# A change to a kernel

A Trainium2 kernel in Tile. Each change is traced through the code before it is run; then its result is given, and at the end why.

## The inputs

From the reference program:

~~~python
D_MODEL = 1024
BATCH = 1
SEQ = 256
DEPTH = 1
N_META = 16
DN_HEADS = 4
DN_HEAD_DIM = 128
DN_WIDTH = DN_HEADS * DN_HEAD_DIM
DN_CONV = 4
DN_CHUNK = 64
SB_HEADS = 8
SB_HEAD_DIM = 64
SB_WIDTH = SB_HEADS * SB_HEAD_DIM
SB_BLOCK = 128
N_BRANCH = 2
IN_COLS = 4 * DN_WIDTH + 2 * DN_HEADS + 3 * SB_WIDTH + N_BRANCH * D_MODEL
SPLIT_POINTS = [3 * DN_WIDTH, 4 * DN_WIDTH, 4 * DN_WIDTH + DN_HEADS, 4 * DN_WIDTH + 2 * DN_HEADS,
                4 * DN_WIDTH + 2 * DN_HEADS + 3 * SB_WIDTH]
COL_DN_V0 = 2 * DN_WIDTH
COL_SB_V0 = 4 * DN_WIDTH + 2 * DN_HEADS + 2 * SB_WIDTH
N_GROUPS = 4
EXPERTS_PER_GROUP = 8
TOP_K_IN_GROUP = 2
EXPERT_FF = 256
DEEPNORM_ALPHA = (2.0 * DEPTH) ** 0.25
DEEPNORM_BETA = (8.0 * DEPTH) ** -0.25
LN_EPS = 1e-5
RMS_EPS = 1e-6
kernel_name = "hybrid_gdn_stickbreak_hiermoe_block"
~~~

## The kernel

This version passes the check below. Parts that the changes do not touch are left out, as marked.

~~~python
from contextlib import ExitStack
import concourse.bass as bass
import concourse.tile as tile
from concourse import mybir
from concourse._compat import with_exitstack
F32 = mybir.dt.float32
F32R = mybir.dt.float32r
BF16 = mybir.dt.bfloat16
I32 = mybir.dt.int32
U32 = mybir.dt.uint32
AF = mybir.ActivationFunctionType
ALU = mybir.AluOpType
AX = mybir.AxisListType
PSUM = bass.MemoryType.PSUM
P = 128
D = 1024
KT = 8
NM = 16
NT = 256
L = NM + NT
HD = 4
HS = 8
NG = 4
EG = 8
NE = NG * EG
FF = 256
CAP = 64
NSLOT = 2 * NT
EXU = 11
EXL = 2
EXD = 2
NB = 4
ND = 2
POOLQ = (7, 9, 11, 13, 15)
WB = 3
WR = 3
DVE_SUB = (6, 8, 10)
OVJ = 13
NW1 = 10
NW2 = 12
LN_EPS = 1e-5
RMS_EPS = 1e-6
ALPHA = 2.0 ** 0.25
NEG = -1.0e30
def f32(ap):
    return ap.bitcast(F32)
def bc(ap, shape):
    return ap.broadcast_to(shape)
def weave(fill, *chains):
    done = [0.0] * len(chains)
    live = [True] * len(chains)
    for _ in fill:
        for i, (g, n) in enumerate(chains):
            done[i] += n
            while live[i] and done[i] >= 1.0:
                done[i] -= 1.0
                live[i] = next(g, "end") != "end"
def drain(g):
    for _ in g:
        pass
@with_exitstack
def block_kernel(ctx: ExitStack, tc: tile.TileContext, io, out, dbg=None):
    nc = tc.nc
    V, A, G, T, S = nc.vector, nc.scalar, nc.gpsimd, nc.tensor, nc.sync
    ctx.enter_context(tc.manual_schedule(engines={mybir.EngineType.Pool}))
    A.preload_act_table_set("silu_and_others")
    const = ctx.enter_context(tc.tile_pool(name="const", bufs=1))
    psp_cm = tc.tile_pool(name="psp", bufs=1, space=PSUM)
    psp = psp_cm.__enter__()
    PB = {"acc": 2, "gd": 3, "sb": 3}
    def ps(tag, name):
        return psp.tile([P, 512], F32, tag=tag, bufs=PB[tag], name=name)
    def v4(t):
        return t.rearrange("p (h t) -> p h t", h=HD)
    late_cm = tc.tile_pool(name="late", bufs=1)
    lt = late_cm.__enter__()
    br_cm = tc.tile_pool(name="br", bufs=1)
    br = br_cm.__enter__()
    ht_cm = tc.tile_pool(name="ht", bufs=1)
    ht = ht_cm.__enter__()
    x0_cm = tc.tile_pool(name="x0", bufs=1)
    x0 = x0_cm.__enter__()
    xt = [x0.tile([P, D], F32, name=f"x{i}") for i in range(2)]
    xm = x0.tile([NM, D], F32, name="xm")
    rows = x0.tile([96, P], F32, name="rows")
# ... lines 86 to 93 left out
    NROW = 81
    wba = ht.tile([P, KT, 8], F32, name="wba")
    alog = ht.tile([P, HD], F32, name="alog")
    dtb = ht.tile([P, HD], F32, name="dtb")
    ident = const.tile([P, P], F32, name="ident")
    G.memset(ident, 0.0)
    G.affine_select(ident, ident, pattern=[[-1, P]], compare_op=ALU.not_equal, fill=1.0, base=0, channel_multiplier=1)
    one1 = const.tile([P, 1], F32, name="one1")
    V.memset(one1, 1.0)
    half = ht.tile([P, HD], F32, name="half")
    V.memset(half, 0.5)
    mhalf = const.tile([P, HD], F32, name="mhalf")
    V.memset(mhalf, -0.5)
    le = ht.tile([P, P], F32, name="le")
    G.memset(le, 1.0)
    G.affine_select(le, le, pattern=[[1, P]], compare_op=ALU.is_ge, fill=0.0, base=0, channel_multiplier=-1)
    gt = ht.tile([P, P], F32, name="gt")
    G.memset(gt, 1.0)
    G.affine_select(gt, gt, pattern=[[-1, P]], compare_op=ALU.is_gt, fill=0.0, base=0, channel_multiplier=1)
    ones = ht.tile([P, P], F32, name="ones")
    G.memset(ones, 1.0)
    def same(t, b, n):
        t = t.rearrange("p (r j) -> p r j", j=b)
        G.affine_select(t, t, pattern=[[-b, n // b], [0, b]], compare_op=ALU.is_ge, fill=0.0, base=0, channel_multiplier=1)
        G.affine_select(t, t, pattern=[[b, n // b], [0, b]], compare_op=ALU.is_ge, fill=0.0, base=b - 1, channel_multiplier=-1)
    lem = ht.tile([64, 64], F32, name="lem")
    G.tensor_copy(lem, le[:64, :64])
    same(lem, 16, 64)
    gtm = ht.tile([64, 64], F32, name="gtm")
    G.tensor_copy(gtm, gt[:64, :64])
    same(gtm, 16, 64)
    def norm_stats(xa, n, name):
        st = const.tile([P, 2, 6], F32, name=f"st_{name}", tag="st", bufs=3)
        for i in range(2):
            V.bn_stats(st[:n, i, :], xa[:n, i * 512:(i + 1) * 512])
        return row_stats(st, n, name)
    def row_stats(st, n, name):
        mv = const.tile([P, 2], F32, name=f"mv_{name}", tag="mv", bufs=8)
        V.bn_aggr(mv[:n], st[:n])
        r = const.tile([P, 1], F32, name=f"rs_{name}", tag="rs", bufs=8)
        G.tensor_scalar(r[:n], mv[:n, 1:2], LN_EPS, None, op0=ALU.add)
        G.tensor_tensor(r[:n], r[:n], mhalf[:n, :1], op=ALU.pow)
        return mv, r
    warm = x0.tile([P, 512], F32, name="warm")
# ... lines 138 to 148 left out
    cols = const.tile([P, NROW], F32, name="cols")
    A.copy(cols, ptr[:, :NROW])
    gcol = lambda k: cols[:, k:k + 1]
    bcol = lambda k: cols[:, 8 + k:9 + k]
# ... lines 153 to 155 left out
    hTh = ht.tile([P, KT, L], F32R, name="hTh")
    hTl = ht.tile([P, KT, L], F32R, name="hTl")
    for k in range(KT):
        pt = ps("gd" if k % 2 else "sb", f"pt{k}")
        for xa, n, c0 in ((xt[0], P, NM), (xm, NM, 0), (xt[1], P, NM + P)):
            T.transpose(pt[:, c0:c0 + n], xa[:n, k * P:(k + 1) * P], ident[:n, :n])
        hf = x0.tile([P, L], F32, name=f"hf{k}", tag="hf", bufs=3)
        if k % 4:
            A.activation(hf, pt[:, :L], AF.Identity, bias=bcol(k), scale=gcol(k))
            V.tensor_copy(hTh[:, k, :], hf)
        else:
            V.tensor_scalar(hf, pt[:, :L], gcol(k), bcol(k), op0=ALU.mult, op1=ALU.add)
            A.copy(hTh[:, k, :], hf)
        V.tensor_sub(hTl[:, k, :], hf, f32(hTh[:, k, :]))
    x0_cm.__exit__(None, None, None)
    gs_cm = tc.tile_pool(name="gs", bufs=1, reuse_waits="tile")
    mx = gs_cm.__enter__()
    def load_split(src, name, pool=None, bufs=WB, sub=None):
        a, b = src.shape[1:]
        raw, wh, wl = (
            pl_.tile([P, 1024], dt, name=f"{n}_{name}", tag=n, bufs=bf).rearrange("p (a b) -> p a b", a=a)
            for n, dt, pl_, bf in (("wr", F32, lt, WR), ("wh", F32R, pool or lt, bufs), ("wl", F32R, pool or lt, bufs)))
        S.dma_start(raw, src)
        A.copy(wh, raw)
        (sub or V).tensor_sub(wl, raw, f32(wh))
        return wh, wl
    def mm3(pt, lh, ll, rh, rl, first, last):
        T.matmul(pt, lh, rh, start=first, stop=False)
        T.matmul(pt, lh, rl, start=False, stop=False)
        T.matmul(pt, ll, rh, start=False, stop=last)
    w_in = io["w_in"].rearrange("(k p) c -> p k c", p=P)
    todo, split = [], []
    def columns(c0, n, n0, use):
        todo.extend((c0 + j * P, n0, use, j) for j in range(n // P))
    def project(n):
        for _ in range(n):
            i = project.i
            while len(split) < min(i + WB, len(todo)):
                c = todo[len(split)][0]
                split.append(load_split(w_in[:, :, c:c + P], f"in{c}", sub=V if len(split) in DVE_SUB else G))
            c, n0, use, j = todo[i]
            wh, wl = split[i]
            pt = ps("sb" if i % 2 and i < 16 else "acc", f"pj{c}")
            for k in range(KT):
                mm3(pt[:, n0:L], wh[:, k, :], wl[:, k, :], hTh[:, k, n0:], hTl[:, k, n0:], k == 0, k == KT - 1)
            use(pt, j)
            project.i += 1
            yield
    project.i = 0
    hsel = ht.tile([64, HD], F32, name="hsel")
    lt_ = ht.tile([P, P], F32, name="lt_")
    ltm = ht.tile([64, 64], F32, name="ltm")
    idb = const.tile([P, P], BF16, name="idb")
    ltb = const.tile([P, P], BF16, name="ltb")
    negu = ht.tile([P, P], BF16, name="negu")
    negm = ht.tile([P, P], BF16, name="negm")
    off = {b: ht.tile([P, P], F32, name=f"off{b}") for b in (4, 8, 16, 32, 64, 128)}
    n2 = ht.tile([P, P], F32, name="n2")
    def masks():
        G.memset(hsel, 1.0)
        G.affine_select(hsel, hsel, pattern=[[-16, HD]], compare_op=ALU.is_ge, fill=0.0, base=0, channel_multiplier=1)
        G.affine_select(hsel, hsel, pattern=[[16, HD]], compare_op=ALU.is_ge, fill=0.0, base=15, channel_multiplier=-1)
# ... lines 218 to 223 left out
        G.tensor_scalar(negu, gt, NEG, None, op0=ALU.mult)
# ... lines 225 to 235 left out
        G.affine_select(n2, n2, pattern=[[-1, P]], compare_op=ALU.not_equal, fill=1.0, base=0, channel_multiplier=1)
        yield
    qkv = mx.tile([P, 12, L], F32, name="qkv")
# ... lines 239 to 241 left out
    def conv_use(r):
        def use(pt, j):
            y = qkv[:, r + j, :]
            A.activation(y, pt[:, :L], AF.Identity, scale=ccol(3, r + j))
            for s in (1, 2, 3):
                V.scalar_tensor_tensor(y[:, s:], pt[:, :L - s], ccol(3 - s, r + j), y[:, s:], op0=ALU.mult, op1=ALU.add)
            A.activation(y, y, AF.Silu)
        return use
    zT = mx.tile([P, 4, NT], F32, name="zT")
    def z_use(pt, j):
        A.activation(zT[:, j, :], pt[:, NM:L], AF.Sigmoid)
        V.scalar_tensor_tensor(zT[:, j, :], pt[:, NM:L], ngcol, zT[:, j, :], op0=ALU.mult, op1=ALU.mult)
    odT = [br.tile([P, HD, NT], F32R, name=f"od{n}") for n in "hl"]
    sqT = mx.tile([P, 4, NT], F32, name="sqT")
    skT = mx.tile([P, 4, L], F32, name="skT")
    sv = [mx.tile([P, 512], F32, name=f"sv{i}") for i in range(2)]
    svm = [mx.tile([64, 512], F32, name=f"svm{i}") for i in range(2)]
    for t in svm:
        V.memset(t, 0.0)
    osT = [br.tile([P, 4, NT], F32R, name=f"os{n}") for n in "hl"]
    N0, N1 = NM + P, NM + 2 * P
    wms = [mx.tile([P, 64], F32, name=f"wm{i}") for i in range(2)]
    for w in wms:
        V.memset(w, 0.0)
    def sq_use(pt, j):
        A.copy(sqT[:, j, :], pt[:, NM:L])
    def sk_use(pt, j):
        A.copy(skT[:, j, :], pt[:, :L])
    def sv_use(pt, j):
        t = mx.tile([P, L], F32, name=f"svT{j}", tag="svT", bufs=2)
        A.copy(t, pt[:, :L])
        pt2 = ps("sb", f"psv{j}")
        for i, (n, c0) in enumerate(((P, NM), (P, NM + P), (NM, 0))):
            T.transpose(pt2[:n, i * P:(i + 1) * P], t[:, c0:c0 + n], ident)
        cs = slice(j * P, (j + 1) * P)
        for i in range(2):
            A.copy(sv[i][:, cs], pt2[:, i * P:(i + 1) * P])
            A.copy(svm[i][32 * i:32 * i + NM, cs], pt2[:NM, 2 * P:3 * P])
    gate = br.tile([P, 16, NT], F32, name="gate")
    def gate_use(pt, j):
        A.activation(gate[:, j, :], pt[:, NM:L], AF.Sigmoid, bias=bgcol(j))
# ... lines 283 to 295 left out
    wbh = mx.tile([P, KT, 8], F32R, name="wbh")
    wbl = mx.tile([P, KT, 8], F32R, name="wbl")
# ... lines 298 to 302 left out
    baT = mx.tile([8, 64 + NT], F32, name="baT")
    A.copy(baT[:, 64:], pba[:8, NM:L])
    A.copy(baT[:, :64].rearrange("p (h t) -> p h t", h=HD), bc(pba[:8, None, :NM], [8, HD, NM]))
    pbt = ps("gd", "pbt")
    for c in range(2):
        T.transpose(pbt[:, c * 8:c * 8 + 8], baT[:, 64 + c * P:64 + (c + 1) * P], ident[:8, :8])
    T.transpose(pbt[:64, 16:24], baT[:, :64], ident[:8, :8])
    bb = mx.tile([P, 9], F32, name="bb")
    aa = mx.tile([P, 9], F32, name="aa")
# ... lines 312 to 316 left out
    jm = mx.tile([64, 2, HD], F32, name="jm")
# ... lines 318 to 322 left out
    gg = mx.tile([P, 9], F32, name="gg")
    beta = mx.tile([P, 9], F32, name="beta")
    dec = mx.tile([P, 3, 8], F32, name="dec")
    decm = mx.tile([64, 1], F32, name="decm")
    nedec = mx.tile([P, 8], F32, name="nedec")
# ... lines 328 to 330 left out
    def gating():
        xin = mx.tile([P, 3, 9], F32, name="xin")
# ... lines 333 to 336 left out
        je = mx.tile([64, HD], F32, name="je")
# ... lines 338 to 343 left out
        zz = mx.tile([P, 9], F32, name="zz")
# ... lines 345 to 347 left out
        z2 = mx.tile([P, 9], F32, name="z2")
        V.tensor_mul(z2, zz, zz)
        poly = mx.tile([P, 9], F32, name="poly")
# ... lines 351 to 353 left out
        V.scalar_tensor_tensor(poly, poly, 1.0, zz, op0=ALU.add, op1=ALU.mult)
        V.tensor_scalar_mul(poly, poly, 2.0)
        V.scalar_tensor_tensor(poly, aa, 0.0, poly, op0=ALU.max, op1=ALU.add)
# ... lines 357 to 365 left out
    def invert(n, nh, mtf, name, box):
        bufs = 1 if n == 64 else 2
        def pst(nm):
            return ps("gd", f"{nm}{name}")[:n, :nh * n].rearrange("p (h t) -> p h t", h=nh)
        def level(b):
            mb = mx.tile([n, nh, n], F32R, name=f"mb{b}{name}", tag=f"mb{n}", bufs=2 * bufs)
            G.tensor_tensor(mb, mtf, bc(off[b][:n, None, :n], [n, nh, n]), op=ALU.mult)
            return mb
        pT = mx.tile([n, nh, n], F32R, name=f"pT{name}", tag=f"pT{n}", bufs=bufs)
        pN = mx.tile([n, nh, n], F32R, name=f"pN{name}", tag=f"pN{n}", bufs=bufs)
        V.tensor_mul(pT, mtf, bc(n2[:n, None, :n], [n, nh, n]))
        p0 = pst("i0")
        for h in range(nh):
            T.transpose(p0[:, h, :], f32(pT[:, h, :]), ident[:n, :n])
        A.copy(pN, p0)
        mb = level(4)
        yield
        b, top = 4, 16 if n == 64 else P
        while b <= top:
            nxt = level(2 * b) if b < top else None
            px = pst(f"x{b}")
            for h in range(nh):
                T.matmul(px[:, h, :], mb[:, h, :], pN[:, h, :], start=True, stop=True)
            xo = mx.tile([n, nh, n], F32R, name=f"xo{b}{name}", tag=f"xo{n}", bufs=bufs)
            A.copy(xo, px)
            py = pst(f"y{b}")
            for h in range(nh):
# ... lines 393 to 404 left out
        xo = mx.tile([n, nh, n], F32R, name=f"xo{name}", tag=f"xo{n}", bufs=bufs)
# ... lines 406 to 409 left out
        tT = mx.tile([n, nh, n], F32, name=f"tT{name}", tag=f"mb{n}", bufs=2 * bufs)
# ... lines 411 to 414 left out
    def junk():
        return mx.tile([P, P], F32, name="junk", tag="junk", bufs=2)
    def meta(box):
        kTm = mx.tile([P, 64], F32, name="kTm")
        vTm = mx.tile([P, 64], F32, name="vTm")
# ... lines 420 to 422 left out
        ssm = mx.tile([64, 1], F32, name="ssm")
        A.activation(junk()[:64], pk[:64, :P], AF.Square, accum_out=ssm)
        vsm = mx.tile([64, 1], F32, name="vsm")
        V.tensor_scalar_add(ssm, ssm, RMS_EPS)
        G.tensor_tensor(vsm, ssm, half[:64, :1], op=ALU.pow)
        sm = mx.tile([64, 1], F32, name="sm")
        V.reciprocal(sm, ssm)
        V.tensor_mul(sm, sm, beta[:64, 8:9])
        vscm = mx.tile([64, P], F32, name="vscm")
        coefm = mx.tile([64, 1], F32, name="coefm")
        V.tensor_mul(coefm, sm, decm)
        coef4 = mx.tile([64, HD], F32, name="coef4")
        V.tensor_scalar(coef4, hsel, coefm, None, op0=ALU.mult)
        kdm = mx.tile([64, HD, P], F32, name="kdm")
# ... lines 437 to 439 left out
        am = mx.tile([64, 64], F32, name="am")
# ... lines 441 to 444 left out
        em = mx.tile([64, 64], F32, name="em")
        A.activation(em, pd[:64, :64], AF.Exp)
        V.tensor_mul(em, em, ltm)
        mtfm = mx.tile([64, 1, 64], F32, name="mtfm")
# ... lines 449 to 460 left out
        vpm = mx.tile([64, P], F32, name="vpm")
        A.copy(vpm, pv[:64, :P])
        pS = ps("gd", "pSm")
        for h in range(HD):
            T.matmul(pS[:, h * P:(h + 1) * P], kdm[:, h, :], vpm, start=True, stop=True)
        St = mx.tile([P, HD, P], F32, name="St0", tag="St", bufs=2)
        A.copy(St.rearrange("p h t -> p (h t)"), pS)
        box.append(St)
        yield
    def local(c, box):
        tok = slice(NM + c * P, NM + (c + 1) * P)
        Aall = mx.tile([P, HD, P], F32, name=f"Aall{c}", tag="gtmp", bufs=2)
# ... lines 473 to 475 left out
        for h in range(HD):
            T.matmul(pD[:, h, :], Aall[:, h, :], le, start=True, stop=False)
            T.matmul(pD[:, h, :], idb, negu, start=False, stop=True)
        E = mx.tile([P, HD, P], F32, name=f"E{c}", tag="E", bufs=2)
        A.activation(E, pD, AF.Exp)
        Es = mx.tile([P, HD, P], F32, name=f"Es{c}", tag="gtmp", bufs=2)
# ... lines 482 to 486 left out
        ssk = mx.tile([P, HD], F32, name=f"ssk{c}")
# ... lines 488 to 490 left out
        if c == 0:
            kd = mx.tile([P, HD, P], F32, name=f"kd{c}")
            V.tensor_mul(kd, pk, bc(esuf(c)[:, :, None], [P, HD, P]))
        V.tensor_scalar_add(ssk, ssk, RMS_EPS)
        s = mx.tile([P, HD], F32, name=f"s{c}")
        V.reciprocal(s, ssk[:, :HD])
        V.tensor_mul(s, s, beta[:, 4 * c:4 * c + 4])
        vs = mx.tile([P, HD], F32, name=f"vs{c}")
# ... lines 499 to 503 left out
        mtf = mx.tile([P, HD, P], F32, name=f"mtf{c}", tag="mtf", bufs=2)
# ... lines 505 to 515 left out
        rq = mx.tile([P, HD], F32, name=f"rq{c}")
        for h in range(HD):
            A.activation(junk(), pq[:, h, :], AF.Square, accum_out=rq[:, h:h + 1])
        V.tensor_scalar(rq, rq, RMS_EPS, float(P), op0=ALU.add, op1=ALU.mult)
        G.tensor_tensor(rq, rq, mhalf, op=ALU.pow)
# ... lines 521 to 524 left out
        vsc = mx.tile([P, HD, P], F32, name=f"vsc{c}", tag="vsc", bufs=2)
# ... lines 526 to 532 left out
    def scan_state(c, st, box):
# ... lines 534 to 545 left out
        vt = mx.tile([P, HD, P], F32, name=f"vt{c}", tag="vt", bufs=1)
# ... lines 547 to 551 left out
        o = mx.tile([P, HD, P], F32, name=f"o{c}", tag="gtmp", bufs=2)
        for h in range(HD):
            A.activation(o[:, h, :], pqS[:, h, :], AF.Copy, scale=edec(c)[:, h:h + 1])
        if c == 0:
# ... lines 556 to 558 left out
            Sn = mx.tile([P, HD, P], F32, name=f"St{c + 1}", tag="St", bufs=2)
# ... lines 560 to 567 left out
        sso = mx.tile([P, HD], F32, name=f"sso{c}")
# ... lines 569 to 573 left out
        G.tensor_tensor(sso, sso, mhalf, op=ALU.pow)
# ... lines 575 to 581 left out
        of = mx.tile([P, HD, P], F32, name=f"of{c}", tag="gtmp", bufs=2)
        V.tensor_mul(of, poT, zT[:, :, c * P:(c + 1) * P])
        A.copy(odT[0][:, :, c * P:(c + 1) * P], of)
        V.tensor_sub(odT[1][:, :, c * P:(c + 1) * P], of, f32(odT[0][:, :, c * P:(c + 1) * P]))
        if dbg and "odT" in dbg:
            S.dma_start(dbg["odT"][:, :, c * P:(c + 1) * P], of)
        yield
    def both(a, b):
        live = [a, b]
        while live:
            for g in list(live):
                if next(g, "end") == "end":
                    live.remove(g)
            yield
    def delta_net():
        st, boxes = [], ([], [])
        gating()
        yield
        m = meta(st)
        yield from both(both(local(0, boxes[0]), local(1, boxes[1])), m)
        for c in range(2):
            yield from scan_state(c, st, boxes[c])
    def stick_breaking():
        for j in range(4):
            po = ps("sb", f"po{j}")
            for e in range(2):
# ... lines 608 to 610 left out
                for c, (c0, n) in enumerate(((0, N0), (N0, N1))):
                    T.matmul(pz[:, c0:c0 + n], sqT[r, j, c * P:(c + 1) * P], skT[r, j, :n], start=True, stop=False)
                    T.matmul(pz[:, c0 + n - P:c0 + n], idb, negm, start=False, stop=True)
                sg = mx.tile([P, N0 + N1], F32, name=f"sg{h}", tag="sg", bufs=3)
                kp = mx.tile([P, N0 + N1], F32, name=f"kp{h}", tag="kp", bufs=2)
# ... lines 616 to 629 left out
                wT = mx.tile([P, 3, P], F32, name=f"wT{h}", tag="wT", bufs=2)
                A.copy(wT.rearrange("p a b -> p (a b)"), pw[:, :3 * P])
                wTm = mx.tile([64, P], F32, name=f"wTm{h}", tag="wTm", bufs=2)
                V.tensor_copy(wTm, pw[:64, 3 * P:4 * P])
                hc = slice(64 * h, 64 * h + 64)
                T.matmul(po[r, :P], sv[0][:, hc], wT[:, 0, :], start=True, stop=False)
                T.matmul(po[r, :P], svm[0][:, hc], wTm, start=False, stop=True)
                T.matmul(po[r, P:NT], sv[0][:, hc], wT[:, 1, :], start=True, stop=False)
                T.matmul(po[r, P:NT], sv[1][:, hc], wT[:, 2, :], start=False, stop=False)
                T.matmul(po[r, P:NT], svm[1][:, hc], wTm, start=False, stop=True)
                yield
            osf = mx.tile([P, NT], F32, name=f"osf{j}", tag="osf", bufs=2)
            A.copy(osf, po[:, :NT])
            A.copy(osT[0][:, j, :], osf)
            V.tensor_sub(osT[1][:, j, :], osf, f32(osT[0][:, j, :]))
            if dbg and "osT" in dbg:
# ... lines 646 to 658 left out
    ex_cm = tc.tile_pool(name="ex", bufs=1, side="right", reuse_waits="tile")
    ex = ctx.enter_context(ex_cm)
    raw = {}
    units = []
    def unit(name):
        i = (len(units) - EXU - EXD) % (EXU + EXL) if len(units) >= EXU + EXD else EXL
        units.append(name)
        return (mp if i < EXL else ex).tile([P, 2048], F32, name=name, tag="ru", bufs=EXL if i < EXL else EXU)
    def load_pair(j):
        gu = {}
        for e in (2 * j, 2 * j + 1):
            for c in range(2):
                t = gu[e, c] = unit(f"gu{e}{c}").rearrange("p (a k f) -> p a k f", a=2, k=4)
                for i, nm in enumerate(("expert_w_gate", "expert_w_up")):
                    S.dma_start(t[:, i], io[nm][e].rearrange("(p k) f -> p k f", k=KT)[:, 4 * c:4 * c + 4, :])
        for e in (2 * j, 2 * j + 1):
            dn_ = unit(f"dn{e}").rearrange("p (r d) -> p r d", r=2)
            S.dma_start(dn_, io["expert_w_down"][e].rearrange("(p r) d -> p r d", r=2))
            raw[e] = ([gu[e, 0], gu[e, 1]], dn_)
    def load_rows(a, b):
        t = unit(a).rearrange("p (a d) -> p a d", a=2)
        for i, nm in enumerate((a, b)):
            S.dma_start(t[:, i, :], io[nm].partition_broadcast(P))
        return t[:, 0, :], t[:, 1, :]
    tl_cm = tc.tile_pool(name="tl", bufs=1, side="right", reuse_waits="tile")
    tl = tl_cm.__enter__()
    mgT = [tl.tile([P, KT, NT], F32R, name=f"mg{n}") for n in "hl"]
    wr = tl.tile([P, KT, NG + NE], F32, name="wr")
    wrs = const.tile([P, KT, NG + NE], F32, name="wrs")
    wrg = tl.tile([P, KT, NG], F32, name="wrg")
    wre = tl.tile([P, NG, KT, EG], F32, name="wre")
    bias = const.tile([P, NG + NE], F32, name="bias")
    g1, b1 = (const.tile([P, KT], F32, name=f"{n}1") for n in "gb")
# ... lines 692 to 707 left out
    wsum = const.tile([P, NG + NE], F32, name="wsum")
    V.tensor_copy(wsum, pws[:, :NG + NE])
    for f in range(0, KT, 2):
        ws = [(load_split(io[nm][:, f * P:(f + 2) * P].rearrange("(k p) c -> p k c", p=P), f"{nm}{f}"), o_)
              for nm, o_ in (("w_branch_dn", odT), ("w_branch_sb", osT))]
        for j in range(2):
            cs = slice(j * P, (j + 1) * P)
            pts = []
            for b, ((wh, wl), o_) in enumerate(ws):
                pt = ps("acc" if b else "sb", f"pbr{f + j}_{b}")
                for k in range(4):
                    mm3(pt[:, :NT], wh[:, k, cs], wl[:, k, cs], o_[0][:, k, :], o_[1][:, k, :], k == 0, k == 3)
                pts.append(pt)
            t0 = tl.tile([P, NT], F32, name=f"m0{f + j}", tag="m0", bufs=2)
            t1 = tl.tile([P, NT], F32, name=f"m1{f + j}", tag="m1", bufs=2)
            V.tensor_mul(t0, pts[0][:, :NT], gate[:, f + j, :])
            V.tensor_mul(t1, pts[1][:, :NT], gate[:, 8 + f + j, :])
            V.tensor_add(t0, t0, t1)
            A.copy(mgT[0][:, f + j, :], t0)
            V.tensor_sub(mgT[1][:, f + j, :], t0, f32(mgT[0][:, f + j, :]))
    br_cm.__exit__(None, None, None)
    wo_cm = tc.tile_pool(name="wo", bufs=1, reuse_waits="tile")
    wo = wo_cm.__enter__()
    xr = [tl.tile([P, D], F32, name=f"xr{i}") for i in range(2)]
    gb = [tl.tile([P, D], F32, name=f"gb{i}", tag="gb", bufs=2) for i in range(2)]
# ... lines 733 to 738 left out
        G.tensor_tensor(xr[i], xr[i], gb[0], op=ALU.mult)
        G.tensor_tensor(xr[i], xr[i], gb[1], op=ALU.add)
    h1 = [const.tile([P, D], F32, name=f"h1_{i}") for i in range(2)]
    lg = const.tile([P, 2, NG + NE], F32, name="lg")
    hv = [h1[t].rearrange("p (q k) -> p k q", k=KT) for t in range(2)]
    norm = []
    def logits(t, h1T):
        for k4 in range(2):
            pt = ps("gd" if k4 else "sb", f"h1T{t}{k4}")
            for k in range(4):
                T.transpose(pt[:, k * P:(k + 1) * P], hv[t][:, 4 * k4 + k, :], ident)
            (V.tensor_copy, A.copy)[k4](h1T[:, 4 * k4:4 * k4 + 4, :], pt.rearrange("p (k t) -> p k t", k=4))
        plg = ps("gd", f"plg{t}")[:, :NG + NE]
        for k in range(KT):
            T.matmul(plg, h1T[:, k, :], wrs[:, k, :], start=k == 0, stop=k == KT - 1)
        mv, r = row_stats(st1[t], P, f"l1{t}")
        nmu, nmr = (const.tile([P, 1], F32, name=f"{n}{t}") for n in ("nmu", "nmr"))
        V.tensor_scalar_mul(nmu, mv[:, 0:1], -1.0)
        V.tensor_mul(nmr, nmu, r)
        V.scalar_tensor_tensor(lg[:, t], wsum, nmu, plg, op0=ALU.mult, op1=ALU.add)
        V.scalar_tensor_tensor(lg[:, t], lg[:, t], r, bias, op0=ALU.mult, op1=ALU.add)
        norm.append((r, nmr))
    st1 = [const.tile([P, 2, 6], F32, name=f"st1{i}") for i in range(2)]
    for n in range(2):
        pts = [ps("acc", f"pw{n}_{t}") for t in range(2)]
        ns = slice(n * 512, (n + 1) * 512)
        ws = [load_split(io["w_out"][k2 * P:(k2 + 2) * P, ns].rearrange("(k p) c -> p k c", p=P), f"o{n}{k2}", wo, 4)
              for k2 in range(0, KT, 2)]
        if n:
            load_pair(0)
            load_pair(1)
        for t in range(2):
            ts_ = slice(t * P, (t + 1) * P)
            for k in range(KT):
                wh, wl = ws[k // 2]
                mm3(pts[t], mgT[0][:, k, ts_], mgT[1][:, k, ts_], wh[:, k % 2, :], wl[:, k % 2, :], k == 0, k == KT - 1)
            V.scalar_tensor_tensor(h1[t][:, ns], xr[t][:, ns], ALPHA, pts[t], op0=ALU.mult, op1=ALU.add)
            V.bn_stats(st1[t][:, n, :], h1[t][:, ns])
            if n and t == 0:
                logits(t, tl.tile([P, KT, P], F32, name=f"h1T{t}", tag="gb", bufs=2))
# ... lines 779 to 781 left out
    mo = ctx.enter_context(tc.tile_pool(name="mo", bufs=1, reuse_waits="tile"))
    rt_cm = tc.tile_pool(name="rt", bufs=1, reuse_waits="tile")
    rt = rt_cm.__enter__()
    xnh = rt.tile([P, 2, KT, P], F32R, name="xnh")
    xnl = rt.tile([P, 2, KT, P], F32R, name="xnl")
    desc = rt.tile([P, EG], F32, name="desc")
    G.iota(desc, [[-1, EG]], base=EG, channel_multiplier=0, allow_small_or_imprecise_dtypes=True)
    oneb = rt.tile([P, P], BF16, name="oneb")
    G.memset(oneb, 1.0)
    iot = rt.tile([P, NSLOT], F32, name="iot")
    G.iota(iot, [[1, NSLOT]], base=0, channel_multiplier=0, allow_small_or_imprecise_dtypes=True)
    ready = {}
    def split_q(e, q, sub):
        tags = (("wh", NB), ("wl", NB)) if (e, q) not in ((1, 0), (1, 1)) else (("dh", ND), ("dl", ND))
        wh, wl = (mo.tile([P, 1024], F32R, name=f"{n}{e}{q}", tag=n, bufs=b).rearrange("p (a k f) -> p a k f", k=2, a=2) for n, b in tags)
        src = raw[e][0][q // 2][:, :, 2 * (q % 2):2 * (q % 2) + 2, :]
        A.copy(wh, src)
        sub.tensor_sub(wl, src, f32(wh))
        ready[e, q] = wh, wl
    quarters = iter([(e, q) for e in range(NE) for q in range(4)])
    def split_next(n, sub):
        for _ in range(n):
            e, q = next(quarters, (NE, 0))
            if e < NE:
                split_q(e, q, G if 4 * e + q in POOLQ else sub)
    split_next(2, G)
    logits(1, mo.tile([P, KT, P], F32, name="h1T1", tag="xs", bufs=1))
    psp_cm.__exit__(None, None, None)
    psm = ctx.enter_context(tc.tile_pool(name="psm", bufs=1, space=PSUM, reuse_waits="tile"))
    def pm(tag, name):
        return psm.tile([P, 512], F32, tag=tag, bufs=2 if tag == "g" else 1, name=name)
    for t in range(2):
        r, nmr = norm[t]
        A.activation(h1[t], h1[t], AF.Identity, bias=nmr, scale=r)
        A.copy(xnh[:, t], hv[t])
        G.tensor_sub(xnl[:, t], hv[t], f32(xnh[:, t]))
    split_next(NB - 2, G)
    split_next(2, G)
    smod = mo.tile([P, 1], F32, name="smod")
    G.iota(smod[:CAP], [[0, 1]], base=0, channel_multiplier=1, allow_small_or_imprecise_dtypes=True)
    G.iota(smod[CAP:], [[0, 1]], base=0, channel_multiplier=1, allow_small_or_imprecise_dtypes=True)
    gl = lg[:, :, :NG]
    def warm_up(src, n, name):
        pwm = pm("g", name)
        for _ in range(n):
            T.matmul(pwm[:src.shape[1], :P], src, ident, start=True, stop=True)
    warm_up(lg.rearrange("p t c -> p (t c)"), NW1, "pwm1")
    def r2(name, n=1):
        return rt.tile([P, 2, n], F32, name=name)
    def argmax(x, n, name):
        m, a, b, o = r2(f"{name}m"), r2(f"{name}a", n), r2(f"{name}b"), r2(f"{name}o", n)
        V.tensor_reduce(m, x, axis=AX.X, op=ALU.max)
        V.tensor_tensor(a, x, bc(m, [P, 2, n]), op=ALU.is_equal)
        V.tensor_mul(a, a, bc(desc[:, None, :n], [P, 2, n]))
        V.tensor_reduce(b, a, axis=AX.X, op=ALU.max)
        V.tensor_tensor(o, a, bc(b, [P, 2, n]), op=ALU.is_equal)
        return m, o
    gm, og = argmax(gl, NG, "g")
    ogx = bc(og[:, :, :, None], [P, 2, NG, EG])
    sl4 = rt.tile([P, 2, NG, EG], F32, name="sl4")
    V.tensor_mul(sl4, lg[:, :, NG:].rearrange("p t (g e) -> p t g e", g=NG), ogx)
# ... lines 843 to 845 left out
    V.scalar_tensor_tensor(s8, o1, NEG, s8, op0=ALU.mult, op1=ALU.add)
    m2, o2 = argmax(s8, EG, "b")
    AA, CW = [], []
    for i, o_ in enumerate((o1, o2)):
        a = rt.tile([P, 2, NG, EG], F32, name=f"as{i}")
        V.tensor_mul(a, ogx, bc(o_[:, :, None, :], [P, 2, NG, EG]))
        AA.append(a.rearrange("p t g e -> p t (g e)"))
    asb = rt.tile([P, 2, NE], BF16, name="asb")
    V.tensor_add(asb, AA[0], AA[1])
    pr = pm("y", "pr")
    T.matmul(pr[:, :NE], ltb, asb[:, 0, :], start=True, stop=True)
    T.matmul(pr[:, NE:2 * NE], oneb, asb[:, 0, :], start=True, stop=False)
    T.matmul(pr[:, NE:2 * NE], ltb, asb[:, 1, :], start=False, stop=True)
    T.matmul(pr[:, 2 * NE:3 * NE], oneb, asb[:, 0, :], start=True, stop=False)
    T.matmul(pr[:, 2 * NE:3 * NE], oneb, asb[:, 1, :], start=False, stop=True)
    rkc = rt.tile([P, 3, NE], F32, name="rkc")
    V.tensor_copy(rkc.rearrange("p a e -> p (a e)"), pr[:, :3 * NE])
    warm_up(rkc.rearrange("p a e -> p (a e)"), NW2, "pwm2")
    rk, cnt = rkc[:, :2, :], rkc[:, 2, :]
    offs = rt.tile([P, NE], F32, name="offs")
    V.tensor_tensor_scan(offs, bc(one1, [P, NE]), cnt, 0.0, op0=ALU.mult, op1=ALU.add)
    V.tensor_sub(offs, offs, cnt)
    pos = rt.tile([P, 2, NE], F32, name="pos")
    V.tensor_add(pos, rk, bc(offs[:, None, :], [P, 2, NE]))
    psel = []
    for i in range(2):
        q, b = rt.tile([P, 2, NE], F32, name=f"q{i}"), r2(f"po{i}")
        V.tensor_mul(q, pos, AA[i])
        V.tensor_reduce(b, q, axis=AX.X, op=ALU.add)
        psel.append(b)
    xp = ctx.enter_context(tc.tile_pool(name="xp", bufs=1, side="right", reuse_waits="tile"))
    XS = xp.tile([P, KT, NSLOT + CAP], F32, name="XS")
    XA = xp.tile([P, KT, 2 * CAP], F32, name="XA")
    S2 = rt.tile([P, 2, NSLOT], F32R, name="S2")
    S1 = [S2[:, t, :] for t in range(2)]
    px = {}
    def gather(c, k, tag):
        pt = px[c, k] = pm(tag, f"px{c}{k}").rearrange("p (k s) -> p k s", k=2)
        for i in range(2):
            for t in range(2):
                s_ = S1[t][:, c * NT:(c + 1) * NT]
                T.matmul(pt[:, i, :], xnh[:, t, k + i, :], s_, start=t == 0, stop=False)
                T.matmul(pt[:, i, :], xnl[:, t, k + i, :], s_, start=False, stop=t == 1)
    def affine(dst, src, k, act):
        if act:
            A.activation(dst, src, AF.Identity, bias=b1[:, k:k + 1], scale=g1[:, k:k + 1])
        else:
            V.tensor_scalar(dst, src, g1[:, k:k + 1], b1[:, k:k + 1], op0=ALU.mult, op1=ALU.add)
    for c in range(2):
        cs_ = slice(c * NT, (c + 1) * NT)
        for t in range(2):
            s_ = S1[t][:, cs_]
            V.tensor_scalar(s_, iot[:, cs_], psel[0][:, t, :], None, op0=ALU.is_equal)
            V.scalar_tensor_tensor(s_, iot[:, cs_], psel[1][:, t, :], f32(s_), op0=ALU.is_equal, op1=ALU.add)
        for k in range(0, KT, 2):
            gather(c, k, ("g", "g", "t", "y")[k // 2] if c else f"y{k // 4}{k // 2 % 2}")
            if c == 0:
                for i in range(2):
                    affine(XA[:, k + i, :], px[c, k][:, i, :2 * CAP], k + i, i)
    offi = mo.tile([1, NE], I32, name="offi")
    V.tensor_copy(offi, offs[:1])
    def slots(e):
        h = e % 2
        hi, lo = slice(CAP * h, CAP * h + CAP), slice(CAP * (1 - h), CAP * (1 - h) + CAP)
        off_ = nc.values_load(offi[0:1, e:e + 1], engines=(mybir.EngineType.Activation, mybir.EngineType.DVE), min_val=0, max_val=CAP if e < 2 else NSLOT) if e else 0
        if e == 1:
            xs = mp.tile([P, KT, P], F32R, name="xs1", tag="yy", bufs=1)
        else:
            xs = mo.tile([P, KT, P], F32R, name=f"xs{e}", tag="xs", bufs=1)
        win = (XA if e < 2 else XS)[:, :, bass.ds(off_, CAP)] if e else XA[:, :, :CAP]
        A.copy(xs[:, :, hi], win)
        V.tensor_sub(xs[:, :, lo], win, f32(xs[:, :, hi]))
        return xs, hi, lo
    xs0 = slots(0)
    for c in (1, 0):
        for k in range(KT):
            affine(XS[:, k, c * NT:(c + 1) * NT], px[c, k - k % 2][:, k % 2, :], k, k % 2)
    cmax = rt.tile([1, 1], F32, name="cmax")
    V.tensor_reduce(cmax, cnt[:1], axis=AX.X, op=ALU.max)
    cmi = mo.tile([1, 1], I32, name="cmi")
    V.tensor_copy(cmi, cmax)
    mrk = rt.tile([P, 2, NE], BF16, name="mrk")
    t0 = rt.tile([P, 2, NE], F32, name="mrk0")
    V.scalar_tensor_tensor(t0, rk, 1.0, asb, op0=ALU.add, op1=ALU.mult)
    V.tensor_scalar_add(mrk, t0, -1.0)
    prk = pm("t", "prk")
    for t in range(2):
        T.matmul(prk[:NE, t * P:(t + 1) * P], mrk[:, t, :], idb, start=True, stop=True)
    rkT = mo.tile([NE, NT], BF16, name="rkT")
    A.copy(rkT, prk[:NE, :NT])
    ge, gp, dm = r2("ge", NG), r2("gp"), r2("dm")
    V.tensor_sub(ge, gl, bc(gm, [P, 2, NG]))
    A.activation(ge, ge, AF.Sigmoid, scale=-1.0)
    V.reciprocal(ge, ge)
    V.tensor_scalar_add(ge, ge, -1.0)
    V.tensor_reduce(gp, ge, axis=AX.X, op=ALU.add)
    V.reciprocal(gp, gp)
    V.tensor_sub(dm, m1, m2)
    for i in range(2):
        w_ = r2(f"w{i}")
        A.activation(w_, dm, AF.Sigmoid, scale=(1.0, -1.0)[i])
        V.tensor_mul(w_, w_, gp)
        c = rt.tile([P, 2, NE], F32, name=f"cw{i}")
        V.tensor_mul(c, AA[i], bc(w_, [P, 2, NE]))
        CW.append(c)
    cov = mo.tile([P, 2, NE], F32, name="cov")
    V.tensor_add(cov, CW[0], CW[1])
    V.scalar_tensor_tensor(cov, rk, float(CAP), cov, op0=ALU.is_ge, op1=ALU.mult)
    pcs = pm("y", "pcs")
    for i in range(2):
        q, a = rt.tile([P, 2, NE], F32, name=f"qr{i}"), r2(f"rs{i}")
        V.tensor_mul(q, rk, AA[i])
        V.tensor_reduce(a, q, axis=AX.X, op=ALU.add)
        for t in range(2):
            rh = rt.tile([P, P], F32, name=f"rh{t}{i}", tag="rh", bufs=2)
            V.tensor_scalar(rh.rearrange("p (a s) -> p a s", a=2), bc(iot[:, None, :CAP], [P, 2, CAP]), a[:, t, :], None, op0=ALU.is_equal)
            T.matmul(pcs[:, :NE], rh, CW[i][:, t, :], start=t + i == 0, stop=t + i == 2)
    cs = mo.tile([P, NE // 2], F32, name="cs")
    pc2 = pcs[:, :NE].rearrange("p (j h) -> p h j", h=2)
    V.tensor_copy(cs[:CAP], pc2[:CAP, 0, :])
    V.tensor_copy(cs[CAP:], pc2[CAP:, 1, :])
    rt_cm.__exit__(None, None, None)
    mp = ctx.enter_context(tc.tile_pool(name="mp", bufs=1, reuse_waits="tile"))
    xsd, pgd, gsd, scd, hid, pyd = {0: xs0}, {}, {}, {}, {}, {}
    def gate_up(e, q):
        xs = xsd[e][0]
        if q == 0:
            pgd[e] = pm("g", f"pg{e}")
        wh, wl = ready.pop((e, q))
        for k in range(2):
            T.matmul(pgd[e], xs[:, 2 * q + k, :], wh[:, :, k, :], start=q + k == 0, stop=False)
            T.matmul(pgd[e], xs[:, 2 * q + k, :], wl[:, :, k, :], start=False, stop=q == 3 and k == 1)
    def gathered(e):
        _, hi, lo = xsd.pop(e)
        pg = pgd.pop(e)
        gl_ = mp.tile([P, 512], F32, name=f"gl{e}", tag="gl", bufs=1)
        A.copy(gl_[hi], pg[lo])
        if e % 2 == 0:
            gsd[e // 2] = mp.tile([P, 512], F32, name=f"gs{e // 2}", tag="gs", bufs=1)
        V.tensor_add(gsd[e // 2][hi], pg[hi], gl_[hi])
    def scatter_rows(j):
        pt = hid[j] = pm("t", f"pt{j}")
        for h in range(2):
            T.matmul(pt[CAP * h:CAP * h + CAP, NT:], bc(idb[:NE, 2 * j + h:2 * j + h + 1], [NE, CAP]), rkT, start=True, stop=True)
        sc = scd[j] = mp.tile([P, NT], F32R, name=f"sc{j}", tag="sc", bufs=2)
        V.tensor_scalar(sc, pt[:, NT:], smod, None, op0=ALU.is_equal)
    def activate(j):
        gs_ = gsd[j]
        sl_ = mp.tile([P, FF], F32, name=f"sl{j}", tag="sl", bufs=1)
        A.activation(sl_, gs_[:, :FF], AF.Silu)
        V.scalar_tensor_tensor(sl_, gs_[:, FF:], cs[:, j:j + 1], sl_, op0=ALU.mult, op1=ALU.mult)
        gsd[j] = sl_
    def turn(j):
        hv = gsd.pop(j).rearrange("p (q r) -> p r q", r=2)
        for r in range(2):
            T.transpose(hid[j][:, r * P:(r + 1) * P], hv[:, r, :], ident)
    def pad(j):
        hh, hl, hf = pads
        src = hid[j][:, :NT].rearrange("p (r s) -> p r s", r=2)
        A.copy(hh[:, :, :CAP], src[:, :, :CAP])
        A.copy(hf[:, :, CAP:], src[:, :, CAP:])
        V.tensor_sub(hl[:, :, :CAP], src[:, :, :CAP], f32(hh[:, :, :CAP]))
    def split_down(j, n):
        wh, wl = (mo.tile([P, 1024], F32R, name=f"{m}{j}{n}", tag=m, bufs=ND).rearrange("p (r d) -> p r d", r=2) for m in ("dh", "dl"))
        src = raw[2 * j][1][:, :, n * 512:(n + 1) * 512]
        A.copy(wh, src)
        G.tensor_sub(wl, src, f32(wh))
        ready[j, n, "d"] = wh, wl
    def down(j, n, i):
        if i == 0:
            pyd[j, n] = pm("g" if n and j == NE // 2 - 1 else "y", f"py{j}{n}")
        py, (hh, hl, hf) = pyd[j, n], pads
        ns = slice(n * 512, (n + 1) * 512)
        if i:
            for r in range(2):
                T.matmul(py, hf[:, r, :], raw[2 * j + 1][1][:, r, ns], start=False, stop=r == 1)
        else:
            wh, wl = ready.pop((j, n, "d"))
            for r in range(2):
                mm3(py, hh[:, r, :], hl[:, r, :], wh[:, r, :], wl[:, r, :], r == 0, False)
    def cut(j, n):
        py = pyd.pop((j, n))
        yy = mp.tile([P, KT, P], F32R, name=f"yy{j}{n}", tag="yy", bufs=1).rearrange("p (a b) c -> p a (b c)", a=2)
        yh, yl = yy[:, 0, :], yy[:, 1, :]
        A.copy(yh, py)
        V.tensor_sub(yl, py, f32(yh))
        pyd[j, n] = yh, yl
    def scatter(j, n):
        for p_, part in enumerate(pyd.pop((j, n))):
            for t in range(2):
                T.matmul(y[t][n], scd[j][:, t * P:(t + 1) * P], part, start=j == 0 and not p_, stop=p_ == 1 and j == NE // 2 - 1)
    def overflow(t):
        for k4 in range(2):
            pt = pm("g", f"opt{t}{k4}")
            for k in range(4):
                T.transpose(pt[:, k * P:(k + 1) * P], h1[t].rearrange("p (q k) -> p k q", k=KT)[:, 4 * k4 + k, :], ident)
            V.tensor_copy(XA[:, 4 * k4:4 * k4 + 4, :], pt.rearrange("p (k t) -> p k t", k=4))
        with tc.For_i(0, NE, 1) as e:
            one = bass.ds(e, 1)
            occ = mp.tile([P, 1], F32, name="occ")
            V.tensor_copy(occ, cov[:, t, one])
            og = pm("g", f"og{t}")
            for k2 in range(0, KT, 2):
                ogu = f32(mp.tile([P, KT, P], F32R, name="ogu", tag="yy", bufs=1)).rearrange("p (k i f) c -> p i k (f c)", k=2, i=2)
                for i, nm in enumerate(("expert_w_gate", "expert_w_up")):
                    S.dma_start(ogu[:, i], io[nm][one].rearrange("o (p k) f -> p (o k) f", k=KT)[:, k2:k2 + 2, :])
                for k in range(2):
                    T.matmul(og, XA[:, k2 + k, :], ogu[:, :, k, :], start=k2 + k == 0, stop=k2 + k == KT - 1)
            oh = mp.tile([P, FF], F32, name=f"oh{t}", tag="sl", bufs=1)
            A.activation(oh, og[:, :FF], AF.Silu)
            V.scalar_tensor_tensor(oh, og[:, FF:], occ, oh, op0=ALU.mult, op1=ALU.mult)
            pt = pm("t", f"ot{t}")
            for r in range(2):
                T.transpose(pt[:, r * P:(r + 1) * P], oh.rearrange("p (q r) -> p r q", r=2)[:, r, :], ident)
            oT = mp.tile([P, 512], F32, name=f"oT{t}", tag="gl", bufs=1)[:, :NT].rearrange("p (a b) -> p a b", a=2)
            A.copy(oT.rearrange("p a b -> p (a b)"), pt[:, :NT])
            for n in range(2):
                cs_ = slice(n * 512, (n + 1) * 512)
                odn = f32(mp.tile([P, KT, P], F32R, name="odn", tag="yy", bufs=1)).rearrange("p (r d) c -> p r (d c)", r=2)
                S.dma_start(odn, io["expert_w_down"][one].rearrange("o (p r) d -> p (o r) d", r=2)[:, :, cs_])
                py = pm("y", f"oy{t}{n}")
                for r in range(2):
                    T.matmul(py, oT[:, r, :], odn[:, r, :], start=r == 0, stop=r == 1)
                V.scalar_tensor_tensor(h1[t][:, cs_], py, 1.0 / ALPHA, h1[t][:, cs_], op0=ALU.mult, op1=ALU.add)
    G.memset(XS[:, :, NSLOT:], 0.0)
    warmed = mp.tile([P, 1], F32, name="warmed")
    al = mp.tile([P, P], F32, name="al")
    G.tensor_scalar(al, ident, ALPHA, None, op0=ALU.mult)
    pads = []
    for n in "hlf":
        q = mp.tile([P, 2, P], F32 if n == "f" else F32R, name=f"hd{n}")
        G.memset(f32(q), 0.0)
        pads.append(q)
    y = [[pm(f"y{t}{n}", f"y{t}{n}") for n in range(2)] for t in range(2)]
    ms = tc.manual_schedule(engines={mybir.EngineType.PE, mybir.EngineType.Activation, mybir.EngineType.DVE})
    ms.__enter__()
    NJ = NE // 2
    A.activation(warmed, one1, AF.Silu)
    xsd[1] = slots(1)
    for j in range(NJ):
        e = 2 * j
        for e_ in (e, e + 2):
            if e_ < NE and e_ not in raw:
                load_pair(e_ // 2)
        if j > 1:
            cut(j - 2, 1)
            pad(j - 1)
        gate_up(e, 0)
        gate_up(e, 1)
        if j == 1:
            turn(0)
            pad(0)
        split_next(2, V)
        gate_up(e, 2)
        if j > 1:
            scatter(j - 2, 1)
        gate_up(e, 3)
        if j:
            xsd[e + 1] = slots(e + 1)
            gathered(e)
            split_down(j - 1, 1)
            split_next(2, V)
        else:
            gathered(e)
            split_next(2, V)
        if j == OVJ:
            most = nc.values_load(cmi[0:1, 0:1], min_val=0, max_val=NT)
            with tc.If(most > CAP):
                for t in range(2):
                    overflow(t)
        if j:
            down(j - 1, 0, 0)
            down(j - 1, 0, 1)
            cut(j - 1, 0)
        gate_up(e + 1, 0)
        gate_up(e + 1, 1)
        if j:
            split_next(2, V)
        gate_up(e + 1, 2)
        gate_up(e + 1, 3)
        scatter_rows(j)
        split_next(1, V)
        gathered(e + 1)
        activate(j)
        if e + 2 < NE:
            xsd[e + 2] = slots(e + 2)
        split_down(j, 0)
        split_next(1, V)
        if j:
            down(j - 1, 1, 0)
            down(j - 1, 1, 1)
            scatter(j - 1, 0)
            turn(j)
        if j == 3:
            ln1 = load_rows("ln1_g", "ln1_b")
        if j in (5, 6):
            for v, op in zip(ln1, (ALU.mult, ALU.add)):
                G.tensor_tensor(h1[j - 5], h1[j - 5], v, op=op)
        if j == OVJ + 1:
            for t in range(2):
                for n in range(2):
                    T.matmul(y[t][n], al, h1[t][:, n * 512:(n + 1) * 512], start=False, stop=False)
    j = NJ - 1
    pad(j)
    cut(j - 1, 1)
    split_down(j, 1)
    down(j, 0, 0)
# ... lines 1153 to 1162 left out
    st2 = [const.tile([P, 2, 6], F32, name=f"st2{t}", tag="st", bufs=3) for t in range(2)]
# ... lines 1164 to 1166 left out
    mv2, nm2, rs2, nr2 = (const.tile([P, 2, w], F32, name=f"{n}2") for n, w in (("mv", 2), ("nm", 1), ("rs", 1), ("nr", 1)))
# ... lines 1168 to 1180 left out
    A.activation(o, y[t][n], AF.Identity, bias=nmr, scale=r)
# ... lines 1182 to 1187 left out
_SHAPES = {
# ... lines 1189 to 1194 left out
def kernel(**inputs):
    import numpy as np
    import concourse.bacc as bacc
    from concourse.bass_utils import run_bass_kernel_spmd
    nc = bacc.Bacc("TRN2", target_bir_lowering=False, num_devices=1)
    arrays, io = {}, {}
    for name, shape in _SHAPES.items():
        a = np.ascontiguousarray(np.asarray(inputs[name]).reshape(shape))
        arrays[name] = a
        io[name] = nc.dram_tensor(name, shape, mybir.dt.from_np(a.dtype), kind="ExternalInput").ap()
    out = nc.dram_tensor("out", (NT, D), F32, kind="ExternalOutput").ap()
# ... lines 1206 to 1210 left out
~~~

## The check

Each version is built for the chip and then run in the instruction-level simulator with its race detector on. The run must end, and the outputs must be finite and agree with the reference within bounds. A version can fail by a data race, a semaphore race, a deadlock, NaN or inf, wrong values, a read of memory that it has not written, or a refusal by the build. The simulator fills memory that was never written with NaN and refuses most reads of bytes that still belong to an earlier tile. Tile gives a tile its slot at its first write; tiles of one tag take their slots in the order in which the code first writes them, while other ready work may be reordered; a deadlock over slots is found when the kernel is built.

## Change 1, to the kernel above

~~~diff
--- before.py
+++ after.py
@@ -31,7 +31,8 @@
 EXD = 2
 NB = 4
 ND = 2
-POOLQ = (7, 9, 11, 13, 15)
+POOLQ = {3, 7}
+POOLD = False
 WB = 3
 WR = 3
 DVE_SUB = (6, 8, 10)
@@ -803,9 +804,9 @@
         for _ in range(n):
             e, q = next(quarters, (NE, 0))
             if e < NE:
-                split_q(e, q, G if 4 * e + q in POOLQ else sub)
+                split_q(e, q, G if (4 * e + q) % 8 in POOLQ else sub)
     split_next(2, G)
-    logits(1, mo.tile([P, KT, P], F32, name="h1T1", tag="xs", bufs=1))
+    logits(1, mo.tile([P, KT, P], F32, name="h1T1", tag="xs", bufs=2))
     psp_cm.__exit__(None, None, None)
     psm = ctx.enter_context(tc.tile_pool(name="psm", bufs=1, space=PSUM, reuse_waits="tile"))
     def pm(tag, name):
@@ -875,7 +876,7 @@
         psel.append(b)
     xp = ctx.enter_context(tc.tile_pool(name="xp", bufs=1, side="right", reuse_waits="tile"))
     XS = xp.tile([P, KT, NSLOT + CAP], F32, name="XS")
-    XA = xp.tile([P, KT, 2 * CAP], F32, name="XA")
+    XA = f32(mo.tile([P, KT, P], F32R, name="XA", tag="yy", bufs=1))
     S2 = rt.tile([P, 2, NSLOT], F32R, name="S2")
     S1 = [S2[:, t, :] for t in range(2)]
     px = {}
@@ -908,10 +909,7 @@
         h = e % 2
         hi, lo = slice(CAP * h, CAP * h + CAP), slice(CAP * (1 - h), CAP * (1 - h) + CAP)
         off_ = nc.values_load(offi[0:1, e:e + 1], engines=(mybir.EngineType.Activation, mybir.EngineType.DVE), min_val=0, max_val=CAP if e < 2 else NSLOT) if e else 0
-        if e == 1:
-            xs = mp.tile([P, KT, P], F32R, name="xs1", tag="yy", bufs=1)
-        else:
-            xs = mo.tile([P, KT, P], F32R, name=f"xs{e}", tag="xs", bufs=1)
+        xs = mo.tile([P, KT, P], F32R, name=f"xs{e}", tag="xs", bufs=2)
         win = (XA if e < 2 else XS)[:, :, bass.ds(off_, CAP)] if e else XA[:, :, :CAP]
         A.copy(xs[:, :, hi], win)
         V.tensor_sub(xs[:, :, lo], win, f32(xs[:, :, hi]))
@@ -1008,7 +1006,7 @@
     def split_down(j, n):
         wh, wl = (mo.tile([P, 1024], F32R, name=f"{m}{j}{n}", tag=m, bufs=ND).rearrange("p (r d) -> p r d", r=2) for m in ("dh", "dl"))
         src = raw[2 * j][1][:, :, n * 512:(n + 1) * 512]
-        A.copy(wh, src)
+        (G.tensor_copy if POOLD else A.copy)(wh, src)
         G.tensor_sub(wl, src, f32(wh))
         ready[j, n, "d"] = wh, wl
     def down(j, n, i):
@@ -1025,7 +1023,7 @@
                 mm3(py, hh[:, r, :], hl[:, r, :], wh[:, r, :], wl[:, r, :], r == 0, False)
     def cut(j, n):
         py = pyd.pop((j, n))
-        yy = mp.tile([P, KT, P], F32R, name=f"yy{j}{n}", tag="yy", bufs=1).rearrange("p (a b) c -> p a (b c)", a=2)
+        yy = mo.tile([P, KT, P], F32R, name=f"yy{j}{n}", tag="yy", bufs=1).rearrange("p (a b) c -> p a (b c)", a=2)
         yh, yl = yy[:, 0, :], yy[:, 1, :]
         A.copy(yh, py)
         V.tensor_sub(yl, py, f32(yh))
@@ -1034,23 +1032,23 @@
         for p_, part in enumerate(pyd.pop((j, n))):
             for t in range(2):
                 T.matmul(y[t][n], scd[j][:, t * P:(t + 1) * P], part, start=j == 0 and not p_, stop=p_ == 1 and j == NE // 2 - 1)
-    def overflow(t):
+    def overflow(t, hT):
         for k4 in range(2):
             pt = pm("g", f"opt{t}{k4}")
             for k in range(4):
                 T.transpose(pt[:, k * P:(k + 1) * P], h1[t].rearrange("p (q k) -> p k q", k=KT)[:, 4 * k4 + k, :], ident)
-            V.tensor_copy(XA[:, 4 * k4:4 * k4 + 4, :], pt.rearrange("p (k t) -> p k t", k=4))
+            V.tensor_copy(hT[:, 4 * k4:4 * k4 + 4, :], pt.rearrange("p (k t) -> p k t", k=4))
         with tc.For_i(0, NE, 1) as e:
             one = bass.ds(e, 1)
             occ = mp.tile([P, 1], F32, name="occ")
             V.tensor_copy(occ, cov[:, t, one])
             og = pm("g", f"og{t}")
             for k2 in range(0, KT, 2):
-                ogu = f32(mp.tile([P, KT, P], F32R, name="ogu", tag="yy", bufs=1)).rearrange("p (k i f) c -> p i k (f c)", k=2, i=2)
+                ogu = f32(mo.tile([P, KT, P], F32R, name="ogu", tag="yy", bufs=1)).rearrange("p (k i f) c -> p i k (f c)", k=2, i=2)
                 for i, nm in enumerate(("expert_w_gate", "expert_w_up")):
                     S.dma_start(ogu[:, i], io[nm][one].rearrange("o (p k) f -> p (o k) f", k=KT)[:, k2:k2 + 2, :])
                 for k in range(2):
-                    T.matmul(og, XA[:, k2 + k, :], ogu[:, :, k, :], start=k2 + k == 0, stop=k2 + k == KT - 1)
+                    T.matmul(og, hT[:, k2 + k, :], ogu[:, :, k, :], start=k2 + k == 0, stop=k2 + k == KT - 1)
             oh = mp.tile([P, FF], F32, name=f"oh{t}", tag="sl", bufs=1)
             A.activation(oh, og[:, :FF], AF.Silu)
             V.scalar_tensor_tensor(oh, og[:, FF:], occ, oh, op0=ALU.mult, op1=ALU.mult)
@@ -1061,7 +1059,7 @@
             A.copy(oT.rearrange("p a b -> p (a b)"), pt[:, :NT])
             for n in range(2):
                 cs_ = slice(n * 512, (n + 1) * 512)
-                odn = f32(mp.tile([P, KT, P], F32R, name="odn", tag="yy", bufs=1)).rearrange("p (r d) c -> p r (d c)", r=2)
+                odn = f32(mo.tile([P, KT, P], F32R, name="odn", tag="yy", bufs=1)).rearrange("p (r d) c -> p r (d c)", r=2)
                 S.dma_start(odn, io["expert_w_down"][one].rearrange("o (p r) d -> p (o r) d", r=2)[:, :, cs_])
                 py = pm("y", f"oy{t}{n}")
                 for r in range(2):
@@ -1088,8 +1086,8 @@
             if e_ < NE and e_ not in raw:
                 load_pair(e_ // 2)
         if j > 1:
+            pad(j - 1)
             cut(j - 2, 1)
-            pad(j - 1)
         gate_up(e, 0)
         gate_up(e, 1)
         if j == 1:
@@ -1101,18 +1099,17 @@
             scatter(j - 2, 1)
         gate_up(e, 3)
         if j:
-            xsd[e + 1] = slots(e + 1)
-            gathered(e)
             split_down(j - 1, 1)
-            split_next(2, V)
-        else:
-            gathered(e)
-            split_next(2, V)
+        gathered(e)
         if j == OVJ:
             most = nc.values_load(cmi[0:1, 0:1], min_val=0, max_val=NT)
             with tc.If(most > CAP):
+                hT = f32(mo.tile([P, KT, P], F32R, name="hT", tag="xs", bufs=2))
                 for t in range(2):
-                    overflow(t)
+                    overflow(t, hT)
+        split_next(2, V)
+        if e + 2 < NE:
+            xsd[e + 2] = slots(e + 2)
         if j:
             down(j - 1, 0, 0)
             down(j - 1, 0, 1)
@@ -1124,13 +1121,13 @@
         gate_up(e + 1, 2)
         gate_up(e + 1, 3)
         scatter_rows(j)
-        split_next(1, V)
         gathered(e + 1)
         activate(j)
-        if e + 2 < NE:
-            xsd[e + 2] = slots(e + 2)
+        split_next(1, V)
         split_down(j, 0)
         split_next(1, V)
+        if e + 3 < NE:
+            xsd[e + 3] = slots(e + 3)
         if j:
             down(j - 1, 1, 0)
             down(j - 1, 1, 1)
~~~

### Trace

1. Hunks in order.
- `POOLQ = {3, 7}` and `POOLD = False`: constants.
- `split_next`: GpSimd takes the subtract when `(4*e+q) % 8` is 3 or 7. `h1T1` stays on tag "xs" of `mo`, now bufs=2.
- `XA` leaves pool `xp` (F32) and becomes an `f32()` view of an F32R tile, tag "yy", pool `mo`, bufs=1.
- `slots`: every `xs{e}` goes on "xs", bufs=2; `xs1` leaves "yy" of `mp`.
- `split_down`: the engine is chosen by `POOLD`, which selects `A.copy` as before.
- `cut`: `yy` moves from `mp` to `mo`.
- `overflow(t, hT)`: `hT` replaces `XA`; `ogu` and `odn` move to "yy" of `mo`.
- Loop: `pad` precedes `cut`. `split_down(j-1,1)` precedes `gathered(e)`. `hT` is allocated on "xs" inside the `If`. `split_next(2,V)` follows the `If`. `slots(e+2)` and `slots(e+3)` are called earlier. One `split_next(1,V)` moves behind `activate`.

2. Space, per partition. A `[P,8,128]` 4-byte tile is 4096 B. `mo` gains 4096 B for the second "xs" slot and 4096 B for "yy". `xp` loses 4096 B (`XA`) and `mp` loses 4096 B ("yy"). With `mp` open the net is 0. While `rt` and `xp` are both open the net is +4096 B. The total cannot be formed, since pool closings at 779 to 781 are left out.

3. Can the two "xs" slots run out? The first-write order is `h1T1`, `xs0`, `xs1`, `xs2`, and so on, with `hT` between `xs27` and `xs28`. `h1T1` is last read in `logits(1)`, so `xs0` and `xs1` both fit. At j=0, `slots(2)` needs the slot of `xs0`, last read by `gate_up(0,3)`, which is traced earlier. `slots(3)` needs the slot of `xs1`, last read by `gate_up(1,3)`, also earlier. At j=7, `slots(16)` follows `gate_up(14,3)` and `slots(17)` follows `gate_up(15,3)`. At j=14, slots 30 and 31 are made. At j=15, `e+2 = 32` fails both guards. Every `xsd[e]` exists before its `gate_up`.

4. j=13 (OVJ), e=26. At the `If`, `xs26` is finished (`gate_up(26,3)`, `gathered(26)`) and `xs27` is live. `hT` takes the slot of `xs26`. `slots(28)` comes after the block and takes that slot once `hT` is released. Both halves of `hT` are written by `V.tensor_copy(hT[:, 4*k4:4*k4+4, :], ...)` before the matmuls in `For_i` read it. Two live tiles meet two slots.

5. Can the single "yy" slot deadlock? `XA` is written by `affine` and read only by `slots(0)` and `slots(1)`, both before the loop. The first `cut(0,0)` is at j=1. The order then runs `yy00`, `scatter(0,0)` at the end of j=1, `cut(0,1)` at the top of j=2, `scatter(0,1)` mid j=2, `cut(1,0)`. At j=13, `scatter(11,1)` precedes the `If`, so `ogu` and `odn` find the slot free, and `cut(12,0)` follows. Each holder's last reader is traced before the next writer.

6. Is `XA` fully written before it is read? `affine(XA[:, k+i, :], px[...][:, i, :2*CAP], ...)` covers k+i = 0..7 and 128 columns. `slots(1)` reads `ds(off_, 64)` with `max_val=CAP`, ending at column 128 or less. All of it is written.

7. Is the precision of `XA` kept? The storage is F32R, but the write and the read both go through the F32 bitcast, so the operand dtype is F32 on ACT and DVE. The hi/lo split `A.copy(xs[hi], win)`, `V.tensor_sub(xs[lo], win, f32(xs[hi]))` sees a full fp32 value. `XA` feeds no matmul any more. `hT` is written as F32 and read as F32 by `T.matmul(og, hT, ogu)`, with `ogu` also an F32 view, so both operands are fp32 in SBUF. The Trainium skill does not say whether a builder objects to an engine write through such a view.

8. Do quarters stay ahead of `ready.pop`? Before the loop, 2+2+2 = 6 are split: (0,0..3) on "wh/wl" with NB=4, and (1,0),(1,1) on "dh/dl".
- j=0: after `gate_up(0,1)`, (1,2),(1,3) are split. After `gathered(0)`, (2,0),(2,1) are split. The `if j` call is skipped. The end of the trip adds (2,2),(2,3). The "wh" tag then holds exactly 4 live tiles.
- j=1: (3,0),(3,1) follow `gate_up(2,1)`. (3,2),(3,3) follow `gate_up(2,3)`. (4,0),(4,1) follow `gate_up(3,1)`. (4,2),(4,3) follow `gate_up(3,3)`.
- j=15: expert 31 is split, and later calls return `(NE, 0)`.
The counts are 6 at j=0 and 8 later. Each split reuses a slot whose matmul reader is traced earlier.

9. "dh/dl", ND=2. `split_down(0,0)` at the end of j=0 needs the slot of (1,0), read by `gate_up(1,0)`. At j=1, `split_down(0,1)` takes the slot of (1,1), also read. `down(0,0,0)` then frees one slot for `split_down(1,0)`, and `down(0,1,0)` frees the other before `split_down(1,1)` at j=2. Moving `split_down` one call earlier crosses no `down`.

10. ACT and DVE run in program order under `manual_schedule`; the Trainium skill, "PSUM — Partial Sum Buffer", gives these queues as strict FIFO. A cycle would need an instruction waiting on a later one. Steps 3, 5, 8 and 9 show only backward waits. GpSimd is also in manual order (`engines={Pool}`). Its new subtracts, for q=3 of experts 4 to 31, wait on the preceding `A.copy(wh, src)` and on a "wl" slot freed by earlier matmuls. Their operands are SBUF only, which suits an engine without PSUM access.

11. `pad(j-1)` before `cut(j-2,1)`. `pad` reads `hid[j-1]`, transposed by `turn(j-1)` in the previous trip. It overwrites `pads`, last read by `down(j-2,1,*)` in that same trip. `cut` reads `pyd[j-2,1]` and never touches `pads`. Both `pad` readers, ACT and DVE, share the "t" bank; the Trainium skill warns that two engines on one bank and quadrant collide even on reads. Here `V.tensor_sub` depends on `hh`, and Tile serialises same-bank pairs within the tensor, which covers the `hf` copy. The swap leaves those edges intact.

12. PSUM tag "g" (2 slots) at the `If`: `gathered(26)` has already consumed `pg26`, and `pg27` is not yet written, so `opt` and `og` fit. Tag "y": `py(11,1)` was cut at the top of j=13. Tag "t": `hid[12]` was padded at the top.

13. `values_load` registers: each `off_` is consumed inside its own `slots` call, so none crosses the `If`. `XS[:, :, NSLOT:]` is cleared before the loop, ahead of `slots(2)`. The tail at 1153 to 1162 is left out; it calls `cut` and `down`, whose signatures are unchanged.

14. Weighing. No printed line yields a fault. The open risks are a build refusal, from the +4096 B while `rt` and `xp` are both open or from the F32 views of F32R tiles, and the release of `hT` from inside the `If`. The riskiest new access is `hT` on "xs" with `xs27` live. It is closed by placing `xsd[e + 2] = slots(e + 2)` after the block, which keeps the live count at 2. The forecast is a pass.

Verdict before the run: it passes the check (chance of passing: 66 in 100).

### Result

The version passed the check.

## Why change 1 passed

A near version deadlocked:

~~~text
DeadlockException: Deadlock detected!
Tile hT0_6005 (needed by I-6004, BassTileConditionalBlock from kernel.py::1107) is waiting for a slot of tag 'xs' of pool 'mo' (bufs=2); only 1 of that tag's slots is held (by xs27_5913), but this control-flow block can't start until as many are free as its body uses.
Tile gu301_6255 (needed by I-6256, InstDMACopy from kernel.py::674) is waiting for a slot of tag 'ru' of pool 'mp' (bufs=2); all of that tag's slots are held by dn25_5605, gu300_6252.
[cut]
~~~

From that version to this one:

~~~diff
--- before.py
+++ after.py
@@ -1033,6 +1033,5 @@
             for t in range(2):
                 T.matmul(y[t][n], scd[j][:, t * P:(t + 1) * P], part, start=j == 0 and not p_, stop=p_ == 1 and j == NE // 2 - 1)
-    def overflow(t):
-        hT = f32(mo.tile([P, KT, P], F32R, name=f"hT{t}", tag="xs", bufs=2))
+    def overflow(t, hT):
         for k4 in range(2):
             pt = pm("g", f"opt{t}{k4}")
@@ -1106,6 +1105,7 @@
             most = nc.values_load(cmi[0:1, 0:1], min_val=0, max_val=NT)
             with tc.If(most > CAP):
+                hT = f32(mo.tile([P, KT, P], F32R, name="hT", tag="xs", bufs=2))
                 for t in range(2):
-                    overflow(t)
+                    overflow(t, hT)
         split_next(2, V)
         if e + 2 < NE:
~~~

The tightest place is tag "xs" of `mo`, bufs=2, at the `tc.If(most > CAP)` block, `j == OVJ`, e = 26. There `xs26` is finished and `xs27` is live, because `slots(e + 3)` wrote it in trip 12 and `gate_up(27, 0)` comes after the block. So 2 − 1 = 1 slot is free.

The deciding rule comes from the message: a "control-flow block can't start until as many are free as its body uses". In the near version `overflow(t)` allocated `hT{t}` itself, so the body named two "xs" tiles, `hT0` and `hT1`. The message shows `hT0_6005` waiting with one of two slots held by `xs27_5913`; one slot was free and the block still could not start, so its body needed both. `xs27` is released only by matmuls traced after the block, and `manual_schedule` keeps PE in the written order, so the wait never ends. The `gu301_6255` wait on "ru" is likely a consequence.

This version allocates a single `hT = f32(mo.tile(..., name="hT", tag="xs", bufs=2))` inside the `If` and passes it as `overflow(t, hT)`, so the body uses one slot. `xsd[e + 2] = slots(e + 2)` placed after the block keeps that slot free; moving it ahead was not run. The original kernel used `XA` in pool `xp` and put nothing on "xs" in the block. A chip run was not made.

The trace in hindsight. Step 4 decided it: `xs27` live, one `hT`, two slots. It counted live tiles one at a time and never stated the rule that a block starts only when as many slots are free as its body uses; under that counting the near version's `hT0`, `hT1` would also have looked safe. Step 14 credited only the placement of `slots(e + 2)` and missed that the single shared `hT` is equally needed. The pass settles, for build and simulator, the +4096 B while `rt` and `xp` are both open, the F32 views of F32R tiles, and the release of `hT`. Steps 2 and 13 rested on left-out lines; step 11 rested on Tile's bank serialising, which is not printed.

To carry over. When a change puts tiles of a shared tag inside a `tc.If` body that uses no outer tile of that tag, count the tiles of that tag the body uses, up to the tag's `bufs`, against the slots free at entry, leaving out slots whose holder's last reader is kept behind the block (here by `manual_schedule`). The cap matters: in this version `ogu` and `odn` share the one "yy" slot inside the same block, and it passed.
